# A change to a kernel

A Trainium2 kernel in Tile. Each change is traced through the code before it is run; then its result is given, and at the end why.

## The inputs

From the reference program:

~~~python
D_MODEL = 1024
BATCH = 1
SEQ = 128
DEPTH = 2
DEC_BATCH = 1
DEC_SEQ = 256
PAST_LEN = 128
GRID_W = 64
HEAD_DIM = 64
N_HEADS_A = 8
N_KV_A = 2
REP_A = N_HEADS_A // N_KV_A
N_HEADS_C = 4
SSM_WIDTH = 256
SSM_GROUP = 16
SSM_GROUPS = SSM_WIDTH // SSM_GROUP
SSM_STATE = 64
NA_WIN_R = 8
NA_WIN_C = 16
Q_BLOCK = 128
D_FF = -(-8 * D_MODEL // (3 * 256)) * 256
ROPE_THETA = 10000.0
ROT_HALF = HEAD_DIM // 2
ROT_FREQS = ROT_HALF // 2
WIDTH_A = N_HEADS_A * HEAD_DIM
KV_WIDTH_A = N_KV_A * HEAD_DIM
WIDTH_C = N_HEADS_C * HEAD_DIM
N_BRANCH = 3
IN_WIDTH = WIDTH_A + 2 * KV_WIDTH_A + SSM_WIDTH + 3 * WIDTH_C + N_BRANCH * D_MODEL
EPS = 1e-6
kernel_name = "hybrid_flow_backbone_ctx_prefix_step"
F32 = jnp.float32
~~~

The reference program's inputs, by name, type and shape:

~~~text
x_prompt: float32 [1, 128, 1024]
x_sample: float32 [1, 256, 1024]
c: float32 [1, 1024]
cache_ga_k: float32 [1, 2, 128, 2, 64]
cache_ga_v: float32 [1, 2, 128, 2, 64]
cache_na_k: float32 [1, 2, 128, 4, 64]
cache_na_v: float32 [1, 2, 128, 4, 64]
state_ssm: float32 [1, 2, 2, 2, 16, 64]
c_ctx: float32 [1024]
w_mod: float32 [2, 1024, 6144]
b_mod: float32 [2, 6144]
norm1_g: float32 [2, 1024]
w_in: float32 [2, 1024, 4864]
qn_g: float32 [2, 64]
kn_g: float32 [2, 64]
ssm_lam_re: float32 [2, 2, 16, 64]
ssm_lam_im: float32 [2, 2, 16, 64]
ssm_log_step: float32 [2, 2, 16]
ssm_b_re: float32 [2, 2, 16, 64, 16]
ssm_b_im: float32 [2, 2, 16, 64, 16]
ssm_c_re: float32 [2, 2, 16, 16, 64]
ssm_c_im: float32 [2, 2, 16, 16, 64]
ssm_d: float32 [2, 256]
ssm_w_glu: float32 [2, 256, 256]
na_bias: float32 [2, 4, 15, 31]
w_br_a: float32 [2, 512, 1024]
w_br_b: float32 [2, 256, 1024]
w_br_c: float32 [2, 256, 1024]
w_out: float32 [2, 1024, 1024]
norm2_g: float32 [2, 1024]
w_ffn_gu: float32 [2, 1024, 5632]
w_ffn_d: float32 [2, 2816, 1024]
final_g: float32 [1024]
~~~

## The kernel

This version passes the check below. Parts that the changes do not touch are left out, as marked.

~~~python
import math
from contextlib import ExitStack
import numpy as np
import concourse.bacc as bacc
import concourse.bass as bass
import concourse.tile as tile
from concourse import mybir
from concourse.bass_utils import run_bass_kernel_spmd
F32 = mybir.dt.float32
F32R = mybir.dt.float32r
I32 = mybir.dt.int32
AF = mybir.ActivationFunctionType
OP = mybir.AluOpType
AX = mybir.AxisListType
L = 2
D = 1024
KT = 8
T = 384
TP = 128
TS = 256
GRID_W = 64
HD = 64
PAST = 128
# ... lines 24 to 26 left out
GROUPS = ((0, TP, 0), (TP, T, 1))
THIRDS = ((0, 8), (8, 15), (15, 22))
NPOS = 98
NCOL = 97
MASKED = -1e30
O_E, O_G, O_T, O_TAB = 0, 4096, 8192, 9216
O_U4, O_UD, O_Z, O_FREE = 12352, 13128, 14152, 14928
O_KA, O_KC, O_QA, O_QC, O_VX, O_ATT = 4992, 6016, 7040, 8576, 9344, 9728
GATE_SLOTS = [O_FREE + T * i for i in range(11)] + [T * i for i in range(13)]
def rev(ap):
    n = ap.shape[-1]
    q = ap[:, n - 1:n]
    return bass.AP(tensor=q.tensor, offset=q.offset, ap=[list(q.ap[0]), [-1, n]])
class Net:
    def __init__(self, ctx, tc, a, o):
        self.ctx, self.tc, self.nc, self.a, self.o = ctx, tc, tc.nc, a, o
        pool = lambda n, b=1: ctx.enter_context(tc.tile_pool(name=n, bufs=b))
        psum = lambda n, b: ctx.enter_context(
            tc.tile_pool(name=n, bufs=b, space=bass.MemoryType.PSUM))
        self.const = pool("const")
        self.small = pool("small", 2)
        self.tmp = pool("tmp", 5)
        self.wraw = pool("wraw", 3)
# ... lines 50 to 55 stand in the diff
        self.pm = psum("pm", 3)
        self.pss = psum("pss", 3)
        self.pt = psum("pt", 2)
    def at(self, o, *dims):
        n = math.prod(dims)
        ap = self.ar[:, o:o + n]
        names = "abcd"[:len(dims)]
        if len(dims) > 1:
            ap = ap.rearrange(f"p ({' '.join(names)}) -> p {' '.join(names)}",
                              **{c: x for c, x in zip(names[1:], dims[1:])})
        return ap
    def acc(self, i):
# ... lines 68 to 73 stand in the diff
        return i % n
    def dump(self, name, ap):
        if name in self.o:
            self.nc.gpsimd.dma_start(self.o[name], ap)
    def wsplit(self, src, n=1024):
        nc = self.nc
        with self.tc.high_priority(offset=2000):
            raw = self.wraw.tile([128, 1024], F32, name="raw")
            nc.sync.dma_start(raw[:, :n], src)
            hi = self.whi.tile([128, 1024], F32R, name="hi")
            nc.scalar.copy(hi[:, :n], raw[:, :n])
            lo = self.wlo.tile([128, 1024], F32R, name="lo")
            nc.vector.tensor_tensor(lo[:, :n], raw[:, :n], hi.bitcast(F32)[:, :n], op=OP.subtract)
        return hi, lo
    def mm3(self, ps, wh, wl, xh, xl, start, stop):
        mm = self.nc.tensor.matmul
        mm(ps, lhsT=wh, rhs=xh, start=start, stop=False)
        mm(ps, lhsT=wh, rhs=xl, start=False, stop=False)
        mm(ps, lhsT=wl, rhs=xh, start=False, stop=stop)
# ... lines 93 to 99 left out
        v.tensor_scalar(x, src, scale, eps, op0=OP.mult, op1=OP.add)
# ... lines 101 to 104 left out
        for _ in range(3):
# ... lines 106 to 110 left out
    def load_consts(self):
# ... lines 112 to 114 left out
        self.ident = c.tile([128, 128], F32, name="ident")
# ... lines 116 to 131 left out
    def cond(self):
# ... lines 133 to 135 left out
        nc.scalar.activation(t, self.cT, AF.Tanh, scale=0.5)
        nc.vector.tensor_scalar(t, t, 1.0, 0.5, op0=OP.add, op1=OP.mult)
        nc.vector.tensor_tensor(s, t, self.cT, op=OP.mult)
        self.cs = self.const.tile([128, KT, 4], F32R, name="csr")
        nc.vector.tensor_copy(self.cs[:, :, 0::2], s)
        nc.vector.tensor_tensor(self.cs[:, :, 1::2], s, self.cs.bitcast(F32)[:, :, 0::2],
# ... lines 142 to 148 stand in the diff
                for w in (hi, lo):
                    nc.tensor.matmul(ps[:4, :], lhsT=self.cs[:, 2 * kk + k, :],
                                     rhs=w[:, k * 512:(k + 1) * 512],
# ... lines 152 to 158 stand in the diff
        for i in range(4):
            nc.tensor.matmul(pf[:, 2 * i:2 * i + 2], lhsT=m4[:, i * 128:(i + 1) * 128],
                             rhs=self.sel, start=True, stop=True)
# ... lines 162 to 171 stand in the diff
        nc = self.nc
        if k == 0:
            self.ssq = self.tmp.tile([128, T], F32, name="ssq", bufs=1)
            nc.scalar.activation(self.ssq, self.xT[:, 0, :], AF.Square)
        else:
# ... lines 177 to 197 stand in the diff
            am = self.small.tile([128, KT, 2], F32, name="am")
            nc.vector.scalar_tensor_tensor(
# ... lines 200 to 206 stand in the diff
                tt = self.tmp.tile([128, T], F32, name="tp")
                for c0, c1, g in GROUPS:
                    nc.vector.scalar_tensor_tensor(tt[:, c0:c1], self.xT[:, k, c0:c1],
                                                   am[:, k, g:g + 1], bc[:, c0:c1],
                                                   op0=OP.mult, op1=OP.mult)
                for c0, c1, g in GROUPS:
                    nc.scalar.activation(hh[:, k, c0:c1], tt[:, c0:c1], AF.Identity,
                                         bias=sh[:, k, g:g + 1])
                for c0, c1, g in GROUPS:
                    nc.vector.scalar_tensor_tensor(hl[:, k, c0:c1], tt[:, c0:c1],
                                                   sh[:, k, g:g + 1],
# ... lines 218 to 234 stand in the diff
                    kg = kk * kn + k
                    for t in range(3):
                        ts = slice(t * 128, (t + 1) * 128)
                        mm = nc.tensor.matmul
                        mm(ps[t][:, :w], lhsT=hh[:, kg, ts], rhs=hi[:, k * w:(k + 1) * w],
                           start=kg == 0, stop=False)
                        mm(ps[t][:, :w], lhsT=hh[:, kg, ts], rhs=lo[:, k * w:(k + 1) * w],
# ... lines 242 to 257 stand in the diff
                    nc.scalar.copy(self.v[:, t, 128:384], p[:, 0:256])
# ... lines 259 to 271 stand in the diff
            for j in range(4):
                dst = self.u4[32 * j:32 * j + 32, 4 * h:4 * h + 4, c0:c0 + 32]
                src = ps[32 * j:32 * j + 32, :, j::4]
                if j % 2:
                    nc.scalar.copy(dst, src)
                else:
                    nc.vector.tensor_copy(dst, src)
# ... lines 279 to 296 left out
    def s5_lambda(self, pool):
# ... lines 298 to 301 left out
        lr, li, ls = lam[:, 0], lam[:, 1], lam[:, 2]
        mk = lambda nm: pool.tile([128, n], F32, name="sl_" + nm, bufs=1)
        kp = lambda nm: self.const.tile([128, L, 16], F32, name="s5_" + nm)
        fl = lambda ap: ap.rearrange("p l u -> p (l u)")
        mul = lambda d, x, y: v.tensor_tensor(d, x, y, op=OP.mult)
        add = lambda d, x, y: v.tensor_tensor(d, x, y, op=OP.add)
        sub = lambda d, x, y: v.tensor_tensor(d, x, y, op=OP.subtract)
        st, mag, th, k, r, r2, sn, cn, t1, t2 = [mk(s) for s in
# ... lines 310 to 356 left out
    def cmul(self, e, tmp, dr, di, ar, ai, br, bi, n, neg=False):
        t = [tmp[:, i, :, :n] for i in range(4)]
        e.tensor_tensor(t[0], ar, br, op=OP.mult)
        e.tensor_tensor(t[1], ai, bi, op=OP.mult)
        e.tensor_tensor(t[2], ai, br, op=OP.mult)
        e.tensor_tensor(t[3], ar, bi, op=OP.mult)
        e.tensor_tensor(dr, t[0], t[1], op=OP.add if neg else OP.subtract)
# ... lines 364 to 370 stand in the diff
        v.memset(mt[:, 0, :, 0:1], 1.0)
        v.memset(mt[:, 1, :, 0:1], 0.0)
        v.tensor_copy(mt[:, 0, :, 1], self.phr[:, l])
        v.tensor_copy(mt[:, 1, :, 1], self.phi[:, l])
        s = 1
        while s < 64:
            for d in range(2):
                us = slice(8 * d, 8 * d + 8)
                x = [mt[:, r, us, 1:s + 1] for r in range(2)]
                y = [mt[:, r, us, s:s + 1].to_broadcast([128, 8, s]) for r in range(2)]
                z = [mt[:, r, us, s + 1:2 * s + 1] for r in range(2)]
                self.cmul(v, tmp, *z, *x, *y, s)
            s *= 2
        for r in range(2):
            nc.scalar.copy(tab[:, r, :, 0:33], mt[:, r, :, 0:33])
            nc.scalar.copy(tab[:, r, :, 33:98], mt[:, r, :, 0:65])
    def s5_prep(self, l):
# ... lines 388 to 393 left out
        E = self.E = self.at(O_E, 16, 2, 128).rearrange("p u r (a b) -> p u r a b", b=32)
        G = self.G = self.at(O_G, 16, 2, 128)
        TT = self.TT = self.at(O_T, 8, 4, 32)
# ... lines 397 to 401 left out
        for d in range(2):
            bt = self.at(O_FREE + 2048, 2, 8, 32)
# ... lines 404 to 407 left out
            us = slice(8 * d, 8 * d + 8)
# ... lines 409 to 411 left out
            self.cmul(ge, tmp, *gs(0), bt[:, 0], bt[:, 1], bro(self.cfr), bro(self.cfi), 32)
            for pw in range(1, 4):
                self.cmul(ge, tmp, *gs(pw), *gs(pw - 1), *lam, 32)
            es = lambda pw: [ct[:, r] if pw == 0 else
# ... lines 416 to 422 stand in the diff
                                     rhs=ct[:, r, u, :], start=r == 0, stop=r == 1)
            for tau in range(4):
                for j in range(4 - tau):
                    q, i, s = (j, j + tau, 3 - tau) if d == 0 else (j + tau, j, tau)
                    dst = TT[32 * q:32 * q + 32, :, i, :]
                    src = kp[32 * s:32 * s + 32]
                    if d == 1 and tau == 0:
                        v.tensor_tensor(dst, src, dst, op=OP.add)
# ... lines 431 to 445 stand in the diff
        E, G, TT, tab, u4 = self.E, self.G, self.TT, self.tab, self.u4
        so = self.small.tile([128, 2, 16], F32, name="so", bufs=1)
# ... lines 448 to 464 stand in the diff
                br, bi = br[:, :, 0:NCOL], bi[:, :, 0:NCOL]
                gr, gi = mk(f"s_gr{d}", 2), mk(f"s_gi{d}", 2)
                t = [mk(f"s_t{i}") for i in range(4)]
                tn = [x[:, :, 0:NCOL] for x in t]
                tt(tn[0], br, cs, OP.mult)
                tt(tn[3], br, sn, OP.mult)
# ... lines 471 to 505 left out
                tt(gr, t[0], t[1], OP.subtract)
                tt(gi, t[2], t[3], OP.add)
                pos = 32 if d == 0 else 0
# ... lines 509 to 514 stand in the diff
                mm = nc.tensor.matmul
                y = yp[:, i, 0:NCOL]
                mm(y, lhsT=TT[:, p].rearrange("p a b -> p (a b)"), rhs=u4[:, p, :],
# ... lines 518 to 523 left out
            w = pool.tile([128, 4, NCOL], F32, name="s_w")
# ... lines 525 to 527 left out
            nc.scalar.activation(w, w, AF.Tanh, scale=math.sqrt(2.0 / math.pi))
            v.scalar_tensor_tensor(z[:, 4 * h:4 * h + 4], w, 1.0, y, op0=OP.add, op1=OP.mult)
# ... lines 530 to 535 stand in the diff
        yf = self.at(O_TAB, 2, 4 * NCOL)
        eng = 0
        for q in range(4):
            for i in range(4):
                dst = yf[32 * q:32 * q + 32, :, i::4]
                src = z[32 * i:32 * i + 32, q::4, :]
                if eng % 2:
                    nc.scalar.activation(dst, src, AF.Copy, scale=0.5)
# ... lines 544 to 546 left out
        self.dump(f"yf{l}", yf)
        fl = lambda x: x.rearrange("p k t -> p (k t)")[:, 0:8 * NCOL].rearrange(
            "p (a b) -> p a b", b=4 * NCOL)
        yh, yl = fl(self.oh), fl(self.ol)
# ... lines 551 to 557 stand in the diff
                ws = slice(k * 256 + m * 128, k * 256 + m * 128 + 128)
                self.mm3(ps[:, 0:4 * NCOL], hi[:, ws], lo[:, ws], yh[:, k], yl[:, k], k == 0, k == 1)
            th = self.at(O_TAB + 8 * NCOL + 4 * NCOL * m, 4 * NCOL)
            nc.scalar.activation(th, ps[:, 0:4 * NCOL], AF.Tanh, scale=0.5)
            ob = self.tmp.tile([128, T], F32, name="tp")
            for (c0, c1, _), s0 in zip(GROUPS, (0, 132)):
                n = c1 - c0
                v.scalar_tensor_tensor(ob[:, c0:c1], th[:, s0:s0 + n], 1.0, yf[:, m, s0:s0 + n],
                                       op0=OP.add, op1=OP.mult)
# ... lines 567 to 572 stand in the diff
        qg = self.at(O_ATT, 10, HD)
        src = a["qkg"]
        nc.gpsimd.dma_start(qg.rearrange("p h d -> p (h d)"),
# ... lines 576 to 589 stand in the diff
            nc.scalar.activation(sq.rearrange("p h d -> p (h d)"), self.rq[t], AF.Square)
            v.tensor_reduce(ss[:, t * 10:(t + 1) * 10], sq, axis=AX.X, op=OP.add)
        r = self.rsqrt(ss, 30, 1.0 / HD, EPS)
        tt = lambda d, x, y, op: v.tensor_tensor(d, x, y, op=op)
        for t in range(3):
            x = self.rq[t].rearrange("p (h d) -> p h d", d=HD)
            qn = self.at(O_ATT + 640 * 4 + 768 * (t % 2), 12, HD)
            kd = qn[:, 8:12].rearrange("p (g c) d -> p g c d", c=2)
            dup = lambda ap: ap[:, :, None, :].to_broadcast([128, 2, 2, HD])
            t0 = self.at(O_ATT + 640 * (1 + t), 10, HD)
            tt(t0, x, r[:, t * 10:(t + 1) * 10, None].to_broadcast([128, 10, HD]), OP.mult)
            if t == 0:
                tt(qn[:, 0:8], t0[:, 0:8], qg[:, 0:8], OP.mult)
                tt(kd, dup(t0[:, 8:10]), dup(qg[:, 8:10]), OP.mult)
                nc.gpsimd.dma_start(self.o["ga_k"][l], qn[:, 8:12:2, :])
            else:
                tt(t0, t0, qg, OP.mult)
                t1 = self.at(O_ATT + 640, 10, HD)
                rc, rs = self.rope[:, 0, t - 1], self.rope[:, 1, t - 1]
                t05 = t0.rearrange("p h (x f e) -> p h x f e", x=2, f=2)
                t15 = t1.rearrange("p h (x f e) -> p h x f e", x=2, f=2)
                rs4 = rs.rearrange("p (x f e) -> p x f e", x=2, f=2)
                for f in range(2):
                    tt(t15[:, :, :, f, :], t05[:, :, :, 1 - f, :],
                       rs4[:, None, :, f, :].to_broadcast([128, 10, 2, 16]), OP.mult)
                tt(t0, t0, rc[:, None, :].to_broadcast([128, 10, HD]), OP.mult)
# ... lines 616 to 621 stand in the diff
            ps = self.pt.tile([128, 4, 128], F32, name="pt")
            for i in range(4):
                nc.tensor.transpose(ps[:, i, :], qf[:, i * 128:(i + 1) * 128], self.ident)
            nc.scalar.copy(self.QA[:, :, tk], ps)
            ps = self.pt.tile([128, 4, 128], F32, name="pt")
# ... lines 627 to 729 stand in the diff
            for b in range(3):
                hi, lo = self.wsplit(self.a["wg"][l, 3 * m + b])
                ps = self.pm.tile([128, 512], F32, name="pm")
# ... lines 733 to 743 stand in the diff
        mh = self.hp.tile([128, KT, T], F32R, name="hh")
        ml = self.hp.tile([128, KT, T], F32R, name="hl")
        for m in range(KT):
            hi, lo = self.wsplit(self.a["wbr"][l, m])
            tl = []
            for b, (k0, k1) in enumerate(((0, 4), (4, 6), (6, 8))):
# ... lines 750 to 763 left out
    def residual(self, l, ps, m, sec):
        gt = self.section(l, sec)
# ... lines 766 to 769 left out
    def out_proj(self, l, mh, ml):
        for m in range(KT):
            hi, lo = self.wsplit(self.a["wo"][l, m])
            ps = self.pm.tile([128, 512], F32, name="pm")
            for k in range(KT):
                ws = slice(k * 128, (k + 1) * 128)
# ... lines 776 to 782 stand in the diff
            ah = self.actp.tile([128, 8, T], F32R, name="ah")
            al = self.actp.tile([128, 8, T], F32R, name="al")
            for f in range(f0, f1):
                pg = []
                for s in range(2):
                    hi, lo = self.wsplit(self.a["wgu"][l, f, s])
                    ps = self.acc(f)
                    for k in range(KT):
                        ws = slice(k * 128, (k + 1) * 128)
# ... lines 792 to 799 stand in the diff
                i = f - f0
                nc.scalar.copy(ah[:, i, :], sg)
                v.tensor_tensor(al[:, i, :], sg, ah.bitcast(F32)[:, i, :], op=OP.subtract)
            for m in range(KT):
                n = f1 - f0
                hi, lo = self.wsplit(self.a["wd"][l, third, m, :, 0:n * 128], n * 128)
                ps = self.pm.tile([128, 512], F32, name="pm")
                for k in range(n):
                    ws = slice(k * 128, (k + 1) * 128)
                    self.mm3(ps[:, :T], hi[:, ws], lo[:, ws], ah[:, k], al[:, k], k == 0, k == n - 1)
                self.residual(l, ps, m, 5)
                if third == 2:
                    self.norm_sum(m)
    def final(self):
        nc = self.nc
        bc = self.norm_bcast()
        for k in range(KT):
            y = self.tmp.tile([128, T], F32, name="tp")
            nc.vector.scalar_tensor_tensor(y, self.xT[:, k, :], self.gains[:, 2 * L, k:k + 1],
                                           bc[:, :T], op0=OP.mult, op1=OP.mult)
# ... lines 820 to 862 stand in the diff
    with ExitStack() as ctx:
        Net(ctx, tc, a, o).run()
OUTS = dict(yT=[128, KT, T], ga_k=[L, 128, 128], ga_v=[L, 128, 128], na_k=[L, 128, 256],
# ... lines 866 to 869 left out
def layout(x_prompt, x_sample, c, cache_ga_k, cache_ga_v, cache_na_k, cache_na_v, state_ssm, c_ctx,
# ... lines 871 to 934 left out
    nb = np.take(flat, idx.reshape(-1), axis=2).reshape(L, 4, TS, TS)
    nb = np.concatenate([np.zeros((L, 4, TS, PAST), np.float32), nb], -1)
    d["nab"] = A(nb.reshape(L, 2, 2, 2, 128, 384).transpose(0, 3, 1, 4, 2, 5).reshape(L, 2, 2, 128, 768))
    pu = lambda z: z.reshape(L, 2, 8, 2, 64).transpose(3, 4, 0, 1, 2).reshape(128, L, 16)
    st = np.broadcast_to(ssm_log_step[..., None], ssm_lam_re.shape)
# ... lines 940 to 970 left out
~~~

## The check

Each version is built for the chip and then run in the instruction-level simulator with its race detector on. The run must end, and the outputs must be finite and agree with the reference within bounds. A version can fail by a data race, a semaphore race, a deadlock, NaN or inf, wrong values, a read of memory that it has not written, or a refusal by the build. The simulator fills memory that was never written with NaN and refuses most reads of bytes that still belong to an earlier tile. Tile gives a tile its slot at its first write; tiles of one tag take their slots in the order in which the code first writes them, while other ready work may be reordered; a deadlock over slots is found when the kernel is built.

## Change 1, to the kernel above

~~~diff
--- before.py
+++ after.py
@@ -50,6 +50,7 @@
         self.whi = pool("whi", 3)
         self.wlo = pool("wlo", 3)
         self.rots = {}
+        self.filler = None
         self.hp = pool("hp")
         self.ar = pool("arena").tile([128, 19400], F32, name="arena")
         self.qkv = pool("qkv")
@@ -68,6 +69,15 @@
         if i % 2:
             return self.pss.tile([128, 512], F32, name="ps")
         return self.pm.tile([128, 512], F32, name="pm")
+    def fill(self, us):
+        while us > 0 and self.filler is not None:
+            c = next(self.filler, None)
+            if c is None:
+                self.filler = None
+                return
+            us -= c
+    def drain(self):
+        self.fill(1e9)
     def rot(self, key, n):
         i = self.rots.get(key, 0)
         self.rots[key] = i + 1
@@ -142,7 +152,7 @@
                                 op=OP.subtract)
     def modvec(self, l, n):
         nc = self.nc
-        ps = self.pm.tile([128, 512], F32, name="pm")
+        ps = self.pss.tile([128, 512], F32, name="ps")
         for kk in range(4):
             hi, lo = self.wsplit(self.a["wmod"][l, n, kk])
             for k in range(2):
@@ -152,7 +162,7 @@
                                      start=kk == 0 and k == 0 and w is hi,
                                      stop=kk == 3 and k == 1 and w is lo)
             if kk < 3:
-                yield
+                yield 0.85
         m4 = self.small.tile([4, 512], F32, name="m4", bufs=1)
         nc.scalar.copy(m4, ps[:4, :])
         pf = ps
@@ -162,10 +172,16 @@
         nc.vector.tensor_tensor(
             self.mod[l][:, 4 * n:4 * n + 4, :], pf[:, 0:8].rearrange("p (a b) -> p a b", b=2),
             self.bmod[:, l, 4 * n:4 * n + 4, None].to_broadcast([128, 4, 2]), op=OP.add)
-        yield
-    def mod_steps(self, k):
-        for _ in range(k):
-            next(self.modq, None)
+        yield 1.3
+    def mod_pieces(self, n):
+        for _ in range(n):
+            c = next(self.modq, None)
+            if c is None:
+                return
+            yield c
+    def mod_steps(self, n):
+        for _ in self.mod_pieces(n):
+            pass
     def section(self, l, i):
         return self.mod[l][:, i * KT:(i + 1) * KT, :]
     def norm_sum(self, k):
@@ -177,21 +193,24 @@
             sq = self.tmp.tile([128, T], F32, name="tp")
             nc.scalar.activation(sq, self.xT[:, k, :], AF.Square)
             nc.vector.tensor_tensor(self.ssq, self.ssq, sq, op=OP.add)
-    def norm_bcast(self):
-        nc = self.nc
+    def norm_bcast(self, mods=(0, 0)):
+        nc = self.nc
+        self.mod_steps(mods[0])
         ps = self.pt.tile([128, 512], F32, name="pt")
         for t in range(3):
             nc.tensor.matmul(ps[:, t:t + 1], lhsT=self.ssq[:, t * 128:(t + 1) * 128],
                              rhs=self.ones, start=True, stop=True)
         r = self.rsqrt(ps[:, 0:3], 3, 1.0 / D, EPS)
+        self.mod_steps(mods[1])
         bc = self.pt.tile([128, 512], F32, name="pt")
         for t in range(3):
             nc.tensor.matmul(bc[:, t * 128:(t + 1) * 128],
                              lhsT=r[:, t:t + 1].to_broadcast([128, 128]),
                              rhs=self.ident, start=True, stop=True)
         return bc
-    def norm_mod(self, l, which):
-        nc = self.nc
+    def norm_mod(self, l, which, mods=(0, 0)):
+        nc = self.nc
+        bc = self.norm_bcast(mods)
         with self.tc.high_priority(offset=150):
             sh = self.section(l, 3 * which)
             sc = self.section(l, 3 * which + 1)
@@ -200,7 +219,6 @@
                 am, sc, 1.0,
                 self.gains[:, 2 * l + which, :, None].to_broadcast([128, KT, 2]),
                 op0=OP.add, op1=OP.mult)
-            bc = self.norm_bcast()
             hh = self.hp.tile([128, KT, T], F32R, name="hh")
             hl = self.hp.tile([128, KT, T], F32R, name="hl")
             for k in range(KT):
@@ -218,17 +236,16 @@
                                                    hh.bitcast(F32)[:, k, c0:c1],
                                                    op0=OP.add, op1=OP.subtract)
         return hh, hl
-    def project_tok(self, l, hh, hl):
+    def project_tok(self, l, hh, hl, hooks):
         nc, a = self.nc, self.a
         self.rq = [self.qkv.tile([128, 640], F32, name=f"rq{t}") for t in range(3)]
         self.rc = [self.qkv.tile([128, 512], F32, name=f"rc{t}") for t in range(3)]
         self.v = self.qkv.tile([128, 3, 384], F32, name="v")
         self.u4 = self.at(O_U4, 8, NCOL)
-        ud = self.at(O_UD, 8, 4, 32)
-        for n in (1, 0, 2, 3):
+        for n in (1, 0, 3, 2):
             w = 256 if n == 3 else 512
             kn = 1024 // w
-            ps = [self.acc((0, 1, 0, 1)[(1, 0, 2, 3).index(n)]) for _ in range(3)]
+            ps = [self.acc((0, 1, 0, 0)[(1, 0, 3, 2).index(n)]) for _ in range(3)]
             for kk in range(KT // kn):
                 hi, lo = self.wsplit(a["wq"][l, 4 * n + kk])
                 for k in range(kn):
@@ -242,16 +259,17 @@
                            start=False, stop=False)
                         mm(ps[t][:, :w], lhsT=hl[:, kg, ts], rhs=hi[:, k * w:(k + 1) * w],
                            start=False, stop=kg == KT - 1)
+                for h in hooks.get((n, kk), ()):
+                    h()
             for t in range(3):
                 p = ps[t]
+                if n == 1:
+                    self.ups = ps
                 if n == 0:
                     nc.scalar.copy(self.rq[t][:, 0:512], p)
                 elif n == 1:
-                    nc.scalar.copy(ud, p[:, 256:512].rearrange("p (a b) -> p a b", b=32)[:, :, None, :]
-                                   .to_broadcast([128, 8, 4, 32]))
                     nc.scalar.copy(self.rq[t][:, 512:640], p[:, 0:128])
                     nc.scalar.copy(self.v[:, t, 0:128], p[:, 128:256])
-                    self.u_transpose(t, ud)
                 elif n == 2:
                     nc.scalar.copy(self.rc[t], p)
                 else:
@@ -259,13 +277,16 @@
         nc.gpsimd.dma_start(self.o["ga_v"][l], self.v[:, 0, 0:128])
         nc.gpsimd.dma_start(self.o["na_v"][l], self.v[:, 0, 128:384])
         nc.gpsimd.dma_start(self.o["na_k"][l], self.rc[0][:, 256:512])
-    def u_transpose(self, t, ud):
-        nc = self.nc
+    def u_transpose(self, t):
+        nc = self.nc
+        ud = self.at(O_UD, 8, 4, 32)
         if t == 0:
             nc.vector.memset(self.u4[:, :, 32:33], 0.0)
+        nc.scalar.copy(ud, self.ups[t][:, 256:512].rearrange("p (a b) -> p a b", b=32)[:, :, None, :]
+                       .to_broadcast([128, 8, 4, 32]))
         c0 = (0, 33, 65)[t]
         for h in range(2):
-            ps = self.pss.tile([128, 4, 128], F32, name="ps")
+            ps = self.pt.tile([128, 4, 128], F32, name="pt")
             for q in range(4):
                 nc.tensor.transpose(ps[:, q, :], ud[:, 4 * h + q].rearrange("p a b -> p (a b)"),
                                     self.ident)
@@ -364,7 +385,7 @@
         e.tensor_tensor(di, t[2], t[3], op=OP.subtract if neg else OP.add)
     def s5_table(self, l):
         nc = self.nc
-        v = nc.vector
+        v = nc.gpsimd if l == 0 else nc.vector
         tab = self.tab = self.at(O_TAB, 2, 16, NPOS)
         mt = self.at(O_FREE, 2, 16, 65)
         tmp = self.at(O_FREE + 2080, 4, 8, 32)
@@ -416,7 +437,8 @@
                              E[:, us, r, (pw - 1) if d == 0 else (4 - pw), :] for r in range(2)]
             for pw in range(1, 5):
                 self.cmul(nc.gpsimd if l == 0 else v, tmp2, *es(pw), *es(pw - 1), *lam, 32, neg=True)
-            kp = self.pss.tile([128, 16, 32], F32, name="ps")[:, 0:8]
+            yield
+            kp = self.pt.tile([128, 16, 32], F32, name="pt")[:, 0:8]
             for u in range(8):
                 for r in range(2):
                     nc.tensor.matmul(kp[:, u, :], lhsT=GN[:, u, r].rearrange("p a b -> p (a b)"),
@@ -431,15 +453,17 @@
                     else:
                         nc.scalar.copy(dst, src)
             for u in range(0, 8, 2):
-                ps = self.pss.tile([128, 4, 128], F32, name="ps")
+                ps = self.pt.tile([128, 4, 128], F32, name="pt")
                 for i in range(4):
                     nc.tensor.transpose(ps[:, i, :],
                                         GN[:, u + i // 2, i % 2].rearrange("p a b -> p (a b)"),
                                         self.ident)
                 nc.scalar.copy(G[:, 8 * d + u:8 * d + u + 2].rearrange("p u r c -> p (u r) c"), ps)
+            yield
         for p in range(8):
             tp = TT[:, p].rearrange("p a b -> p (a b)")
             v.scalar_tensor_tensor(tp, self.ident, s5d[:, p:p + 1], tp, op0=OP.mult, op1=OP.add)
+        yield
     def s5_scan(self, l, pool):
         nc = self.nc
         v = nc.vector
@@ -448,17 +472,25 @@
         z = self.at(O_Z, 8, NCOL)
         tt = lambda d, x, y, op: v.tensor_tensor(d, x, y, op=op)
         mk = lambda nm, b=1: pool.tile([128, 4, NPOS], F32, name=nm, bufs=b)
+        def bmm(h, d):
+            br = self.pss.tile([128, 4, 128], F32, name="ps")
+            bi = self.pss.tile([128, 4, 128], F32, name="ps")
+            for i in range(4):
+                for r, b in ((0, br), (1, bi)):
+                    nc.tensor.matmul(b[:, i, 0:NCOL], lhsT=G[:, 8 * d + 4 * h + i, r, :],
+                                     rhs=u4[:, 4 * h + i, :], start=True, stop=True)
+            return br, bi
+        todo = [(0, 1), (1, 0), (1, 1)]
+        bq = [bmm(0, 0)]
         for h in range(2):
             H = {}
             for d in range(2):
                 u0 = 8 * d + 4 * h
                 us = slice(u0, u0 + 4)
-                br = self.pss.tile([128, 4, 128], F32, name="ps")
-                bi = self.pss.tile([128, 4, 128], F32, name="ps")
-                for i in range(4):
-                    for r, b in ((0, br), (1, bi)):
-                        nc.tensor.matmul(b[:, i, 0:NCOL], lhsT=G[:, u0 + i, r, :],
-                                         rhs=u4[:, 4 * h + i, :], start=True, stop=True)
+                br, bi = bq.pop(0)
+                self.fill(3)
+                if todo:
+                    bq.append(bmm(*todo.pop(0)))
                 off = 1 - d
                 cs = tab[:, 0, us, off:off + NCOL]
                 sn = tab[:, 1, us, off:off + NCOL]
@@ -509,6 +541,8 @@
                 nc.scalar.copy(so[:, 0, us], gr[:, :, pos])
                 nc.scalar.copy(so[:, 1, us], gi[:, :, pos])
                 H[d] = (gr, gi)
+                self.fill(8)
+            self.fill(8)
             yp = self.pt.tile([128, 4, 128], F32, name="pt")
             for i in range(4):
                 p = 4 * h + i
@@ -530,6 +564,7 @@
         nc.gpsimd.dma_start(self.o["ssm"][l], so.rearrange("p r u -> p (r u)"))
     def s5_glu(self, l):
         nc = self.nc
+        hi, lo = self.wsplit(self.a["wglu"][l], 512)
         v = nc.vector
         tt = lambda d, x, y, op: v.tensor_tensor(d, x, y, op=op)
         z = self.at(O_Z, 8, NCOL)
@@ -551,7 +586,7 @@
         yhf = fl(self.oh.bitcast(F32))
         nc.scalar.copy(yh, yf)
         tt(yl, yf, yhf, OP.subtract)
-        hi, lo = self.wsplit(self.a["wglu"][l], 512)
+        self.fill(4)
         for m in range(2):
             ps = self.pt.tile([128, 512], F32, name="pt")
             for k in range(2):
@@ -567,6 +602,23 @@
             nc.scalar.activation(self.oh[:, 4 + m, :], ob, AF.Copy, scale=0.5)
             v.scalar_tensor_tensor(self.ol[:, 4 + m, :], ob, 0.5, self.oh.bitcast(F32)[:, 4 + m, :],
                                    op0=OP.mult, op1=OP.subtract)
+    def att_prep_c(self, l):
+        nc, a = self.nc, self.a
+        self.KC = self.at(O_KC, 2, 512)
+        self.QC = self.at(O_QC, 2, T)
+        self.vx = (self.at(O_VX, 128), self.at(O_VX + 128, 256))
+        nc.gpsimd.dma_start(self.KC[:, :, 128:256], a["kctxC"][l])
+        nc.gpsimd.dma_start(self.vx[0], a["vctx"][l, :, 0:128])
+        nc.gpsimd.dma_start(self.vx[1], a["vctx"][l, :, 128:384])
+        for t in range(3):
+            tk = slice(t * 128, (t + 1) * 128)
+            ko = (0, 256, 384)[t]
+            ps = self.pt.tile([128, 4, 128], F32, name="pt")
+            for i in range(4):
+                nc.tensor.transpose(ps[:, i, :], self.rc[t][:, i * 128:(i + 1) * 128], self.ident)
+            nc.scalar.copy(self.QC[:, :, tk], ps[:, 0:2, :])
+            nc.scalar.copy(self.KC[:, :, ko:ko + 128], ps[:, 2:4, :])
+            self.fill(1)
     def att_prep(self, l):
         nc, a = self.nc, self.a
         v = nc.vector
@@ -576,14 +628,8 @@
                             bass.AP(tensor=src.tensor, offset=src.offset + l * 640,
                                     ap=[[0, 128], [1, 640]]))
         self.KA = self.at(O_KA, 2, 512)
-        self.KC = self.at(O_KC, 2, 512)
         self.QA = self.at(O_QA, 4, T)
-        self.QC = self.at(O_QC, 2, T)
-        self.vx = (self.at(O_VX, 128), self.at(O_VX + 128, 256))
         nc.gpsimd.dma_start(self.KA[:, :, 128:256], a["kctxA"][l])
-        nc.gpsimd.dma_start(self.KC[:, :, 128:256], a["kctxC"][l])
-        nc.gpsimd.dma_start(self.vx[0], a["vctx"][l, :, 0:128])
-        nc.gpsimd.dma_start(self.vx[1], a["vctx"][l, :, 128:384])
         ss = self.small.tile([128, 30], F32, name="a_ss")
         for t in range(3):
             sq = self.at(O_ATT + 640 * (1 + t), 10, HD)
@@ -616,6 +662,7 @@
                 tt(qn[:, 0:8], t0[:, 0:8], t1[:, 0:8], OP.add)
                 tt(kd, dup(t0[:, 8:10]), dup(t1[:, 8:10]), OP.add)
             qf = qn.rearrange("p h d -> p (h d)")
+            yield
             tk = slice(t * 128, (t + 1) * 128)
             ko = (0, 256, 384)[t]
             kk = slice(ko, ko + 128)
@@ -627,103 +674,132 @@
             for i in range(2):
                 nc.tensor.transpose(ps[:, i, :], qf[:, 512 + i * 128:640 + i * 128], self.ident)
             nc.scalar.copy(self.KA[:, :, kk], ps[:, 0:2, :])
-            ps = self.pt.tile([128, 4, 128], F32, name="pt")
-            for i in range(4):
-                nc.tensor.transpose(ps[:, i, :], self.rc[t][:, i * 128:(i + 1) * 128], self.ident)
-            nc.scalar.copy(self.QC[:, :, tk], ps[:, 0:2, :])
-            v.tensor_copy(self.KC[:, :, kk], ps[:, 2:4, :])
-    def attend(self, l, branch):
-        nc, a = self.nc, self.a
+            yield
+    def att_units(self, l, branch):
+        nh = 8 if branch == 0 else 4
+        out = []
+        for t in range(3):
+            uns = [list(range(b, nh, 2)) for b in range(2)] if t == 0 else [[h] for h in range(nh)]
+            st = {"l": l, "br": branch, "t": t, "nh": nh, "left": len(uns)}
+            out += [dict(st=st, heads=un) for un in uns]
+        return out
+    def att_qk(self, u):
+        nc = self.nc
+        st = u["st"]
+        t, br = st["t"], st["br"]
+        Q, K = (self.QA, self.KA) if br == 0 else (self.QC, self.KC)
+        k0, n = (0, 128) if t == 0 else (128, 384)
+        S = self.pss.tile([128, 512], F32, name="ps")
+        nb = len(u["heads"])
+        u["S"] = S[:, 0:nb * n].rearrange("p (a b) -> p a b", b=n)
+        for i, h in enumerate(u["heads"]):
+            hb = slice((h % 2) * 64, (h % 2) * 64 + 64)
+            ks = h // 4 if br == 0 else h // 2
+            nc.tensor.matmul(u["S"][:, i, :], lhsT=Q[hb, h // 2, t * 128:(t + 1) * 128],
+                             rhs=K[hb, ks, k0:k0 + n], start=True, stop=True)
+    def att_soft(self, u):
+        nc = self.nc
         v = nc.vector
-        nh = 8 if branch == 0 else 4
-        Q, K = (self.QA, self.KA) if branch == 0 else (self.QC, self.KC)
-        vo = 0 if branch == 0 else 128
-        kv = (lambda h: h // 4) if branch == 0 else (lambda h: h)
-        kslot = (lambda h: h // 4) if branch == 0 else (lambda h: h // 2)
-        def scores(out, h, t, k0, n):
-            hb = slice((h % 2) * 64, (h % 2) * 64 + 64)
-            nc.tensor.matmul(out, lhsT=Q[hb, h // 2, t * 128:(t + 1) * 128],
-                             rhs=K[hb, kslot(h), k0:k0 + n], start=True, stop=True)
+        st = u["st"]
+        t, br, l = st["t"], st["br"], st["l"]
+        if "ls" not in st:
+            st["ls"] = self.small.tile([128, 8], F32, name="a_l")
+        nb = len(u["heads"])
+        n = 128 if t == 0 else 384
+        mx = self.small.tile([128, 4], F32, name="a_mx", bufs=4)
+        S, sc = u["S"], 0.125
+        if t and br:
+            h = u["heads"][0]
+            if h % 2 == 0:
+                self.bt = self.at(O_ATT + 3584, 2, 384)
+                nc.scalar.dma_start(self.bt.rearrange("p a b -> p (a b)"),
+                                    self.a["nab"][l, t - 1, h // 2])
+            sb = self.at(O_ATT + 512 * self.rot("P", 4), 1, 384)
+            v.scalar_tensor_tensor(sb[:, 0], S[:, 0], 0.125, self.bt[:, h % 2],
+                                   op0=OP.mult, op1=OP.add)
+            S, sc = sb, 1.0
+        v.tensor_reduce(mx[:, 0:nb], S, axis=AX.X, op=OP.max)
+        v.tensor_scalar(mx[:, 0:nb], mx[:, 0:nb], -sc, None, op0=OP.mult)
+        P = u["P"] = self.at(O_ATT + 512 * self.rot("P", 4), nb, n)
+        for i, h in enumerate(u["heads"]):
+            nc.scalar.activation(P[:, i, :], S[:, i, :], AF.Exp, scale=sc,
+                                 bias=mx[:, i:i + 1], accum_out=st["ls"][:, h:h + 1])
+    def att_tr(self, u):
+        nc = self.nc
+        f = u["P"].rearrange("p a b -> p (a b)")
+        nb = f.shape[1] // 128
+        pp = self.pt.tile([128, 4, 128], F32, name="pt")
+        for i in range(nb):
+            nc.tensor.transpose(pp[:, i, :], f[:, i * 128:(i + 1) * 128], self.ident)
+        PT = u["PT"] = self.at(O_ATT + 2048 + 512 * self.rot("PT", 3), nb, 128)
+        if u["heads"][0] % 2:
+            nc.scalar.copy(PT, pp[:, 0:nb])
+        else:
+            nc.vector.tensor_copy(PT, pp[:, 0:nb])
+    def att_pv(self, u):
+        nc = self.nc
+        st = u["st"]
+        t, br = st["t"], st["br"]
+        if "O" not in st:
+            st["O"] = self.pm.tile([128, 8, HD], F32, name="pm")
+        O, PT = st["O"], u["PT"]
         def vals(h, blk):
-            c = kv(h) * HD
+            c = (h // 4 if br == 0 else h) * HD
             if blk is None:
-                return self.vx[branch][:, c:c + HD]
-            return self.v[:, blk, vo + c:vo + c + HD]
-        for t in range(3):
-            O = self.pt.tile([128, 8, HD], F32, name="pt")
-            ls = self.small.tile([128, 8], F32, name="a_l")
-            if t == 0:
-                units = [range(b, nh, 2) for b in range(2)]
-            else:
-                units = [(h,) for h in range(nh)]
-            for un in units:
-                S = self.pss.tile([128, 4, 128], F32, name="ps")
-                mx = self.small.tile([128, 4], F32, name="a_mx", bufs=4)
-                Pt = self.at(O_ATT + 512 * self.rot("P", 4), 4, 128)
-                if t == 0:
-                    nb = nh // 2
-                    for i, h in enumerate(un):
-                        scores(S[:, i, :], h, 0, 0, 128)
-                    Sv = S[:, 0:nb]
-                    m = mx[:, 0:nb]
-                    sc = 0.125
-                else:
-                    nb = 3
-                    h = un[0]
-                    Sv = S.rearrange("p a b -> p (a b)")[:, 0:384]
-                    scores(Sv, h, t, 128, 384)
-                    m = mx[:, 0:1]
-                    sc = 0.125
-                    if branch == 1:
-                        if h % 2 == 0:
-                            bt = self.at(O_ATT + 3584, 2, 384)
-                            nc.scalar.dma_start(bt.rearrange("p a b -> p (a b)"),
-                                                a["nab"][l, t - 1, h // 2])
-                        sb = self.at(O_ATT + 512 * self.rot("P", 4), 384)
-                        v.scalar_tensor_tensor(sb, Sv, 0.125, bt[:, h % 2], op0=OP.mult, op1=OP.add)
-                        Sv = sb
-                        sc = 1.0
-                v.tensor_reduce(m, Sv, axis=AX.X, op=OP.max)
-                v.tensor_scalar(m, m, -sc, None, op0=OP.mult)
-                if t == 0:
-                    for i, h in enumerate(un):
-                        nc.scalar.activation(Pt[:, i, :], S[:, i, :], AF.Exp, scale=sc,
-                                             bias=mx[:, i:i + 1], accum_out=ls[:, h:h + 1])
-                else:
-                    nc.scalar.activation(Pt.rearrange("p a b -> p (a b)")[:, 0:384], Sv, AF.Exp,
-                                         scale=sc, bias=m, accum_out=ls[:, h:h + 1])
-                pp = self.pss.tile([128, 4, 128], F32, name="ps")
-                for i in range(nb):
-                    nc.tensor.transpose(pp[:, i, :], Pt[:, i, :], self.ident)
-                PT = self.at(O_ATT + 2048 + 512 * self.rot("PT", 3), 4, 128)
-                if un[0] % 2:
-                    nc.scalar.copy(PT[:, 0:nb], pp[:, 0:nb])
-                else:
-                    v.tensor_copy(PT[:, 0:nb], pp[:, 0:nb])
-                if t == 0:
-                    for i, h in enumerate(un):
-                        nc.tensor.matmul(O[:, h, :], lhsT=PT[:, i, :], rhs=vals(h, 0),
-                                         start=True, stop=True)
-                else:
-                    for i, blk in enumerate((None, 1, 2)):
-                        nc.tensor.matmul(O[:, h, :], lhsT=PT[:, i, :], rhs=vals(h, blk),
-                                         start=i == 0, stop=i == 2)
+                return self.vx[br][:, c:c + HD]
+            c += 128 * br
+            return self.v[:, blk, c:c + HD]
+        for i, h in enumerate(u["heads"]):
+            blks = (0,) if t == 0 else (None, 1, 2)
+            for j, blk in enumerate(blks):
+                nc.tensor.matmul(O[:, h, :], lhsT=PT[:, i + j, :], rhs=vals(h, blk),
+                                 start=j == 0, stop=j == len(blks) - 1)
+        st["left"] -= 1
+        if st["left"] == 0:
+            nh = st["nh"]
             rl = self.small.tile([128, 8], F32, name="a_rl")
-            v.reciprocal(rl[:, 0:nh], ls[:, 0:nh])
-            Os = self.at(O_ATT + 4352, 8, HD)
-            v.tensor_tensor(Os[:, 0:nh], O[:, 0:nh],
-                            rl[:, 0:nh, None].to_broadcast([128, nh, HD]), op=OP.mult)
-            of = Os.rearrange("p h d -> p (h d)")
-            ps = self.pt.tile([128, 4, 128], F32, name="pt")
-            for i in range(nh // 2):
-                nc.tensor.transpose(ps[:, i, :], of[:, i * 128:(i + 1) * 128], self.ident)
-            k0 = 0 if branch == 0 else 6
-            ks = slice(k0, k0 + nh // 2)
-            tk = slice(t * 128, (t + 1) * 128)
-            nc.scalar.copy(self.oh[:, ks, tk], ps[:, 0:nh // 2])
-            v.tensor_tensor(self.ol[:, ks, tk], ps[:, 0:nh // 2], self.oh.bitcast(F32)[:, ks, tk],
-                            op=OP.subtract)
-    def gates(self, l, hh, hl):
+            nc.vector.reciprocal(rl[:, 0:nh], st["ls"][:, 0:nh])
+            Os = st["Os"] = self.at(O_ATT + 4352, 8, HD)
+            nc.vector.tensor_tensor(Os[:, 0:nh], O[:, 0:nh],
+                                    rl[:, 0:nh, None].to_broadcast([128, nh, HD]), op=OP.mult)
+    def att_fin(self, st):
+        nc = self.nc
+        nh, t = st["nh"], st["t"]
+        of = st["Os"].rearrange("p h d -> p (h d)")
+        ps = self.pt.tile([128, 4, 128], F32, name="pt")
+        for i in range(nh // 2):
+            nc.tensor.transpose(ps[:, i, :], of[:, i * 128:(i + 1) * 128], self.ident)
+        k0 = 6 * st["br"]
+        ks = slice(k0, k0 + nh // 2)
+        tk = slice(t * 128, (t + 1) * 128)
+        nc.scalar.copy(self.oh[:, ks, tk], ps[:, 0:nh // 2])
+        nc.vector.tensor_tensor(self.ol[:, ks, tk], ps[:, 0:nh // 2],
+                                self.oh.bitcast(F32)[:, ks, tk], op=OP.subtract)
+    def attention(self, units, per, hooks=()):
+        hooks = list(hooks)
+        n = len(units)
+        fin = []
+        for i in range(n + 2):
+            if i < n:
+                self.att_qk(units[i])
+                self.att_soft(units[i])
+            self.fill(per / 2)
+            if 1 <= i <= n:
+                self.att_tr(units[i - 1])
+            for st in fin:
+                self.att_fin(st)
+            fin = []
+            self.fill(per / 2)
+            if i >= 2:
+                self.att_pv(units[i - 2])
+                if units[i - 2]["st"]["left"] == 0:
+                    fin.append(units[i - 2]["st"])
+            if hooks:
+                next(hooks.pop(0), None)
+        self.fill(2 * per)
+        for st in fin:
+            self.att_fin(st)
+    def gate_units(self, l, hh, hl):
         nc = self.nc
         self.gt = {}
         for m in range(KT):
@@ -733,11 +809,14 @@
                 for k in range(KT):
                     ws = slice(k * 128, (k + 1) * 128)
                     self.mm3(ps[:, :T], hi[:, ws], lo[:, ws], hh[:, k], hl[:, k], k == 0, k == KT - 1)
+                    if k < KT - 1:
+                        yield 0.48
                 g = self.at(GATE_SLOTS[3 * m + b], T)
                 nc.scalar.activation(g, ps[:, :T], AF.Tanh, scale=0.5)
+                self.gt[m, b] = g
+                yield 0.48
                 if l == 0:
-                    self.mod_steps(2)
-                self.gt[m, b] = g
+                    yield from self.mod_pieces(1 + (b > 0 and m % 2))
     def merge(self, l):
         nc = self.nc
         v = nc.vector
@@ -776,7 +855,7 @@
                 self.mm3(ps[:, :T], hi[:, ws], lo[:, ws], mh[:, k], ml[:, k], k == 0, k == KT - 1)
             self.residual(l, ps, m, 2)
             self.norm_sum(m)
-    def ffn(self, l, hh, hl):
+    def ffn(self, l, hh, hl, prep=None):
         nc = self.nc
         v = nc.vector
         for third, (f0, f1) in enumerate(THIRDS):
@@ -792,8 +871,10 @@
                         self.mm3(ps[:, :T], hi[:, ws], lo[:, ws], hh[:, k], hl[:, k],
                                  k == 0, k == KT - 1)
                     pg.append(ps)
-                    if l == 0:
-                        self.mod_steps(1 + (f % 5 == 0 and s))
+                    if l == 0 and s:
+                        self.mod_steps(1 + (f % 4 == 0))
+                    if prep and s and f in (2, 8, 14, 18):
+                        next(prep, None)
                 sg = self.tmp.tile([128, T], F32, name="tp")
                 nc.scalar.activation(sg, pg[0][:, :T], AF.Silu)
                 v.tensor_tensor(sg, pg[1][:, :T], sg, op=OP.mult)
@@ -820,43 +901,56 @@
             nc.sync.dma_start(self.o["yT"][:, k], y)
     def dyn(self, name):
         return self.tc.tile_pool(name=name, bufs=1, reuse_waits="tile")
+    def prep(self, l):
+        self.s5_table(l)
+        yield from self.s5_prep(l)
     def run(self):
         tc = self.tc
         self.load_consts()
+        with tc.manual_schedule(engines={mybir.EngineType.PE}):
+            self.body()
+    def body(self):
         self.cond()
-        self.modq = (None for n in range(4) for _ in self.modvec(0, n))
+        self.modq = (c for n in range(4) for c in self.modvec(0, n))
         self.mod_steps(16)
+        self.modq = (c for l, n in [(0, n) for n in range(4, 12)] + [(1, n) for n in range(12)]
+                     for c in self.modvec(l, n))
         for k in range(KT):
             self.norm_sum(k)
-        self.modq = (None for l, n in [(0, n) for n in range(4, 12)] + [(1, n) for n in range(12)]
-                     for _ in self.modvec(l, n))
+        prep = None
         for l in range(L):
-            hh, hl = self.norm_mod(l, 0)
-            self.project_tok(l, hh, hl)
+            hh, hl = self.norm_mod(l, 0, (6 * l, 4 * l))
+            hooks = {(0, t): [lambda t=t: self.u_transpose(t)] for t in range(3)}
             if l == 0:
+                prep = self.prep(0)
                 with self.dyn("lam") as p:
                     self.s5_lambda(p)
-                self.s5_table(0)
-                self.s5_prep(0)
+                next(prep)
+                step = lambda: next(prep, None)
+                hooks[3, 1] = [step]
+                hooks[2, 3] = [step, step, step]
+            self.project_tok(l, hh, hl, hooks)
+            self.filler = self.gate_units(l, hh, hl)
             with self.dyn(f"s5_{l}") as p:
                 self.s5_scan(l, p)
             with self.dyn(f"act_{l}") as p:
                 self.actp = p
                 self.oh = p.tile([128, 8, T], F32R, name="ah")
                 self.ol = p.tile([128, 8, T], F32R, name="al")
+                self.att_prep_c(l)
                 self.s5_glu(l)
-                self.att_prep(l)
-                self.attend(l, 0)
-                self.attend(l, 1)
-                self.gates(l, hh, hl)
+                pa = self.att_prep(l)
+                next(pa)
+                self.attention(self.att_units(l, 1), 1.6, [pa] * 10)
+                for _ in pa:
+                    pass
+                self.attention(self.att_units(l, 0), 1.6)
+                self.drain()
                 mh, ml = self.merge(l)
                 self.out_proj(l, mh, ml)
                 self.dump(f"x1_{l}", self.xT)
-                hh, hl = self.norm_mod(l, 1)
-                if l + 1 < L:
-                    self.s5_table(l + 1)
-                    self.s5_prep(l + 1)
-                self.ffn(l, hh, hl)
+                hh, hl = self.norm_mod(l, 1, (5, 3))
+                self.ffn(l, hh, hl, self.prep(l + 1) if l + 1 < L else None)
                 self.dump(f"x2_{l}", self.xT)
         self.final()
 def build(tc, a, o):
~~~

### Trace

1. Hunks in order.
- `__init__`: `self.filler`. `fill`/`drain`: step a generator by cost.
- `modvec`: its PSUM tile moves from tag `pm` to tag `ps` (pool `pss`, 3 slots); yields now carry costs. `mod_pieces`/`mod_steps`: same queue, counted.
- `norm_bcast`, `norm_mod`: `mods` pieces issued around two `pt` tiles.
- `project_tok`: order 1, 0, 3, 2, new `acc` indices, hooks. `u_transpose`: reads `self.ups`, writes arena `O_UD`, uses `pt`.
- `s5_table`: gpsimd at l=0. `s5_prep`: a generator, `pt` instead of `ps`.
- `s5_scan`: `bmm` ahead, `fill` calls. `s5_glu`: `wsplit` earlier, `fill(4)`.
- `att_prep_c`: new, KC/QC/vx in the arena. `att_prep`: a generator. Attention split into stages, O in `pm`.
- `gate_units`: a generator. `ffn`: new mod counts and `prep` steps.
- `run`/`body`: PE under `manual_schedule`, new order of calls.

2. PSUM total: 3 `pm` + 3 `pss` + 2 `pt` = 8 banks, unchanged. Each tile is at most 512 fp32, one bank of 2 KiB, as the Trainium skill's PSUM page gives it. Space closes.

3. `project_tok` banks. For n=1 the index is 0, so `acc(0)`: three `pm`. For n=0 the index is 1, so `acc(1)`: three `pss`. For n=3 and n=2, `acc(0)`: three `pm` each. `self.ups` holds n=1's three banks until the hooks (0,0), (0,1), (0,2). For n=0, `kn = 1024 // 512 = 2`, so kk is 0..3 and all three hooks fire. n=3 first writes `pm` after those. Evacuation of n=1 copies 0:256 before that, and `self.ups` is assigned before the first hook. Closed for `pm`. For n=0, all three slots of `pss` must be free at once, because the inner loop writes ps[0], ps[1], ps[2] at kk=0, k=0 and none is evacuated before kk=3. Question: can something still hold a `ps` tile then? `modvec` now can, so its pieces must be counted.

4. Pieces per `modvec`: kk = 0, 1, 2 yield, plus the last `yield 1.3`, so 4. The tile is first written in piece 1 and last read in piece 4 (the add into `self.mod`). Initial queue: 4 modvecs = 16 pieces, and `mod_steps(16)` consumes all. Second queue: 8 + 12 = 20 modvecs = 80 pieces.

5. Consumption at l=0:
- `norm_mod(0, 0, (0, 0))`: 0. Thus nothing is open in `project_tok(0)`.
- `gate_units`, all run by `self.drain()`: 24 units at 1 each, plus 1 more for b=1,2 on m=1,3,5,7: 24 + 8 = 32.
- `norm_mod(0, 1, (5, 3))`: 8, running total 40.
- `ffn`: `if l == 0 and s: self.mod_steps(1 + (f % 4 == 0))`: 22 + 6 (f = 0, 4, 8, 12, 16, 20) = 28, total 68.
At 68, 17 modvecs are complete and none is open.

6. At l=1: `norm_mod(1, 0, (6, 4))` takes 6 + 4 = 10, total 78. 76 is 19 whole modvecs; pieces 77 and 78 are kk=0 and kk=1 of `modvec(1, 11)`. Its `ps` tile is written and open. The next pieces come from `norm_mod(1, 1, (5, 3))`, since `gate_units` takes pieces only `if l == 0` and `ffn` likewise. That call is traced after the whole of `project_tok(1)`, the scan, attention and `out_proj`.

7. `project_tok(1)`, n=0: slot A of `pss` is held by `modvec(1, 11)`. ps[0] takes B, ps[1] takes C, ps[2] has no slot. B and C are released only after `nc.scalar.copy(self.rq[t][:, 0:512], p)`, which needs kk=3's matmuls. A is released only after kk=2 and kk=3 of the modvec, later on PE, and PE is in `manual_schedule`, which by its use keeps program order. Question: could those later matmuls overtake if PE were free to reorder? They need new `hi`/`lo` tiles from `wsplit`, 3 slots per tag, first written in code order. All weights of n=0, n=3, n=2 and everything up to `norm_mod(1, 1)` stand ahead in those tags, and the weights of n=0 cannot be released while its matmul into ps[2] waits. The cycle holds either way. The build meets it.

8. Do left-out lines draw extra pieces? Lines 750 to 763 (`merge`) and 766 to 769 (`residual`) are unseen; two further pieces before the projection would avoid the open tile. No printed line shows any, and none is assumed.

9. `s5_scan` in `pss` at l=0, with a modvec possibly open: br1, bi1, mod tile, then `bmm(1, 0)` wants two more. The readers of br1 and bi1 are Vector `tt` calls that otherwise need only `tab` and the `s_t` slots, which earlier Vector work frees, so those slots come free. No cycle. In `ffn`, odd f takes two `ps` plus the mod tile: three, fits.

10. `ffn` runs `next(prep, None)` for f in (2, 8, 14, 18): four steps. `s5_prep` yields twice per d and once at the end: five. At l=0 the steps are 1 + 1 + 3 = 5. At l=1 the fifth, which adds `s5d[:, p:p + 1]` times `self.ident` to `TT`, is never traced. Layer 1 loses its D term: a values fault.

11. Arena order. `att_prep_c` now precedes `s5_glu`. QC is 8576..9344, vx is 9344..9728. `s5_glu` writes `yf = self.at(O_TAB, 2, 4 * NCOL)`: 9216..9992. That covers all of vx and the last 128 columns of QC before attention reads them. Ordered by tile dependencies, so not a race, but the values are wrong in both layers.

12. Gate slots against E at l=1. Fills per h: 3 gives 7 steps, 8 gives 17; 7+17+7+17+17 = 65, two h's 130. Gate n is written at step 8n+8. Gate 13, at step 112, writes 768..1152, over E[4] at 1024, while E of h=1 (in the left-out y matmuls) is used after step 130. Another values fault if E is read there as its layout implies.

13. Attention: O takes one `pm`, an open gate another, of 3. Closed. `att_fin` reads `Os` before the next t's `Os` is written: `fin` is served an iteration later and each t has at least two units. Closed.

14. Ranking: steps 10, 11 and 12 give finite wrong numbers but only once the kernel runs. Step 7's slot cycle, three `ps` tiles needed with one held by an unfinished `modvec(1, 11)`, is found while building and does not depend on timing. The forecast is a deadlock at build; wrong values are next should left-out lines draw the two missing pieces.

Verdict before the run: it deadlocks (chance of passing: 2 in 100).

### Result

The version deadlocked.

~~~text
DeadlockException: Deadlock detected!
Tile s_dc_7861 (needed by I-7862, InstTensorCopy from kernel.py::508) is waiting for a slot of tag 's_dc' (without tag= or offset=, a tile's tag is its name) of pool 's5_1' (bufs=1); all of that tag's slots are held by s_dc_7725.
Tile hi_7441 (needed by I-7442, InstTensorCopy from kernel.py::94) is waiting for a slot of tag 'hi' (without tag= or offset=, a tile's tag is its name) of pool 'whi' (bufs=3); all of that tag's slots are held by hi_7311, hi_7355, hi_7398.
Tile ps_7308 (needed by I-7321, InstMatmult from kernel.py::256) is waiting for a slot of tag 'ps' (without tag= or offset=, a tile's tag is its name) of pool 'pss' (bufs=3); all of that tag's slots are held by ps_7109, ps_7306, ps_7307.
Tile raw_7559 (needed by I-7560, InstDMACopy from kernel.py::92) is waiting for a slot of tag 'raw' (without tag= or offset=, a tile's tag is its name) of pool 'wraw' (bufs=3); all of that tag's slots are held by raw_7439, raw_7469, raw_7511.
If the tiles on a line above must be live at the same time, raise bufs= for their tag or give some of them another tag.
  line 1061, in kernel: with tile.TileContext(nc) as tc:
~~~

## Trying a fix

Step 7 found it: ps_7109 is the tile of modvec(1, 11), while ps_7306 and ps_7307 leave ps_7308 no slot among bufs=3. Two more pieces close it. Steps 10, 11 and 12, and att_prep's qg under attention's P slots, need mending too.

~~~diff
--- before.py
+++ after.py
@@ -33,5 +33,6 @@
 O_U4, O_UD, O_Z, O_FREE = 12352, 13128, 14152, 14928
 O_KA, O_KC, O_QA, O_QC, O_VX, O_ATT = 4992, 6016, 7040, 8576, 9344, 9728
-GATE_SLOTS = [O_FREE + T * i for i in range(11)] + [T * i for i in range(13)]
+GATE_SLOTS = [O_FREE + T * i for i in range(11)] + [
+    T * i for i in (0, 1, 6, 7, 11, 12, 2, 3, 4, 5, 8, 9, 10)]
 def rev(ap):
     n = ap.shape[-1]
@@ -874,5 +875,5 @@
                     if l == 0 and s:
                         self.mod_steps(1 + (f % 4 == 0))
-                    if prep and s and f in (2, 8, 14, 18):
+                    if prep and s and f in (2, 8, 14, 18, 21):
                         next(prep, None)
                 sg = self.tmp.tile([128, T], F32, name="tp")
@@ -920,5 +921,5 @@
         prep = None
         for l in range(L):
-            hh, hl = self.norm_mod(l, 0, (6 * l, 4 * l))
+            hh, hl = self.norm_mod(l, 0, (6 * l, 6 * l))
             hooks = {(0, t): [lambda t=t: self.u_transpose(t)] for t in range(3)}
             if l == 0:
@@ -938,11 +939,9 @@
                 self.oh = p.tile([128, 8, T], F32R, name="ah")
                 self.ol = p.tile([128, 8, T], F32R, name="al")
+                self.s5_glu(l)
                 self.att_prep_c(l)
-                self.s5_glu(l)
-                pa = self.att_prep(l)
-                next(pa)
-                self.attention(self.att_units(l, 1), 1.6, [pa] * 10)
-                for _ in pa:
-                    pass
+                for _ in self.att_prep(l):
+                    self.fill(1.6)
+                self.attention(self.att_units(l, 1), 1.6)
                 self.attention(self.att_units(l, 0), 1.6)
                 self.drain()
~~~

Now 68 + 12 = 80 pieces are spent before project_tok(1), so no modvec holds a ps slot. The fifth prep step restores the D term, glu finishes before QC and vx are written, att_prep ends before P overwrites qg, and gates 11 to 16 avoid the E rows still unread. The risk is scratch in left-out lines of s5_prep or the scan that overlaps the new order, or a further slot cycle. Chance of passing: 74 in 100.

The patched version passed the check.

The pass confirms that no slot cycle remains; the patched version was not run on a chip. The patch cures the fault. It gives up interleaving `att_prep` with branch 1's attention, and the two pieces that `norm_mod(1, 1, (5, 3))` would still have had to issue. Stopping at 76, with `(4 * l, 4 * l)`, would also close it. The `GATE_SLOTS` hunk guesses at reads of E in left-out lines, so "need mending too" is unproven for step 12. No run tested a hunk alone.

## Why change 1 failed

The deciding rule comes from Tile's slot handling, and the message bears it out: a tag with `bufs=3` cannot hold four live tiles when the one to be freed is finished by later code that itself has to wait behind the fourth tile's write.

Before the change `modvec`'s tile was in tag `pm`, so it could not hold a `ps` slot at these lines; by the count, too, none was open there. `gates` took 24 × 2 = 48 pieces and `ffn` 44 + 5 = 49. Their sum, 97, exceeds the 80 queued, so every `modvec` was finished within layer 0 and none was open at the second projection.

On a chip. The build stops while the instructions are being ordered, so no program exists and nothing reaches a chip.

The trace in hindsight. The forecast was right. Steps 5 to 7 decided it, and their counts hold when recounted.

Step 14 says too much in "steps 10, 11 and 12 give finite wrong numbers" as to 12: step 12 made its fault depend on a read of E in left-out lines. Neither a printed line nor a run settles it, since the first run stopped in the build and the passing one had the gate slots reordered along with the rest.

Step 8's doubt about hidden pieces before the projection is answered by the message, which shows an earlier `ps` tile still held. The faults of steps 10 and 11 follow from printed code and were never run alone; the patched version has neither. The trace missed `qg` at `O_ATT`, overwritten by the interleaved attention's `P` slots before t=1 reads it. It also missed that the first `bt` load, at `O_ATT + 3584`, lands on t=1's `qn` (`O_ATT + 3328` to `O_ATT + 4096`) before the hook of the same iteration transposes it. The patched version finishes `att_prep` first, which removes both.

To carry over. When a generator that keeps a PSUM tile across yields moves to a shared tag, sum the pieces consumed before each place that needs all slots of that tag, and check that the sum falls on a boundary where no tile is open, or that the open tile's remaining pieces can run without waiting for that place.
